# A change to a kernel

A Trainium2 kernel in raw Bass. Each change is traced through the code before it is run; then its result is given, and at the end why.

## The inputs

From the reference program:

~~~python
D_MODEL = 2048
BATCH = 1
SEQ = 256
DEPTH = 2
DEC_BATCH = 8
DEC_SEQ = 8
PAST_LEN = 2048
PAGE_SIZE = 128
BRANCH = D_MODEL // 2
N_BRANCH = 3
A_HEADS = 16
A_KV_HEADS = 4
A_HEAD_DIM = BRANCH // A_HEADS
A_GROUP = A_HEADS // A_KV_HEADS
WINDOW = 128
ROPE_THETA = 10000.0
POOL_WINDOWS = (2, 4, 8, 16)
POOL_GROUPS = 4
POOL_GROUP_DIM = BRANCH // POOL_GROUPS
POOL_HIST = 15
C_HEADS = 4
C_KEY = BRANCH // 2
C_DK = C_KEY // C_HEADS
C_DV = BRANCH // C_HEADS
C_GATE_RANK = 16
C_GATE_TAU = 16.0
GLA_CHUNK = 64
EPS = 1e-6
SPLITS = (BRANCH, A_KV_HEADS * A_HEAD_DIM, A_KV_HEADS * A_HEAD_DIM, BRANCH,
          BRANCH, BRANCH,
          C_KEY, C_KEY, BRANCH, C_GATE_RANK, BRANCH,
          N_BRANCH * D_MODEL)
IN_COLS = sum(SPLITS)
kernel_name = 'hybrid_swa_pool_gla_gated_step'
_drawn_inputs = setup_inputs
def setup_inputs(seed: int = 0) -> dict:
    key = jax.random.key(seed)
    ks = jax.random.split(key, 20)
    f32 = jnp.float32
    nrm = lambda k, shape: jax.random.normal(k, shape, dtype=f32)
    return {
        'x_prompt': nrm(ks[0], (BATCH, SEQ, D_MODEL)),
        'x_sample': nrm(ks[1], (DEC_BATCH, DEC_SEQ, D_MODEL)),
        'cache_a_k': nrm(ks[2], (DEPTH, DEC_BATCH, WINDOW, A_KV_HEADS, A_HEAD_DIM)),
        'cache_a_v': nrm(ks[3], (DEPTH, DEC_BATCH, WINDOW, A_KV_HEADS, A_HEAD_DIM)),
        'state_pool': nrm(ks[4], (DEPTH, DEC_BATCH, POOL_HIST, BRANCH)),
        'state_gla': nrm(ks[5], (DEPTH, DEC_BATCH, C_HEADS, C_DK, C_DV)),
        'norm_g': 1.0 + 0.02 * nrm(ks[6], (DEPTH, D_MODEL)),
        'w_in': nrm(ks[7], (DEPTH, D_MODEL, IN_COLS)) * D_MODEL ** -0.5,
        'q_norm_g': 1.0 + 0.02 * nrm(ks[8], (DEPTH, A_HEAD_DIM)),
        'k_norm_g': 1.0 + 0.02 * nrm(ks[9], (DEPTH, A_HEAD_DIM)),
        'sinks': nrm(ks[10], (DEPTH, A_HEADS)),
        'w_pool': nrm(ks[11], (DEPTH, POOL_GROUPS, POOL_GROUP_DIM, POOL_GROUP_DIM)) * POOL_GROUP_DIM ** -0.5,
        'pool_scale': 1.0 + 0.02 * nrm(ks[12], (DEPTH, BRANCH)),
        'w_gate_lr': nrm(ks[13], (DEPTH, C_GATE_RANK, C_KEY)) * C_GATE_RANK ** -0.5,
        'b_gate': 0.1 * nrm(ks[14], (DEPTH, C_KEY)),
        'gla_norm_g': 1.0 + 0.02 * nrm(ks[15], (DEPTH, C_DV)),
        'w_branch': nrm(ks[16], (DEPTH, N_BRANCH, BRANCH, D_MODEL)) * BRANCH ** -0.5,
        'w_out': nrm(ks[17], (DEPTH, D_MODEL, D_MODEL)) * D_MODEL ** -0.5,
    }
def setup_inputs(seed=0):
    import zlib
    import numpy as np
    out = dict(_drawn_inputs(seed))
    spreads = {}
    factors = {'q_norm_g': 58.575, 'sinks': 32.271, 'pool_scale': 7.561, 'gla_norm_g': 6.427}
    for name, (base, spread) in spreads.items():
        noise = np.random.default_rng([zlib.crc32(name.encode()), seed]).standard_normal(out[name].shape)
        drawn = base * np.exp(spread * noise) if base else spread * noise
        out[name] = __import__('jax').numpy.asarray(drawn.astype(out[name].dtype))
    for name, factor in factors.items():
        out[name] = (out[name] * factor).astype(out[name].dtype)
    return out
~~~

## The kernel

This version passes the check below. Parts that the changes do not touch are left out, as marked.

~~~python
from contextlib import ExitStack
import concourse.bass as bass
from concourse import mybir
F32 = mybir.dt.float32
F32R = mybir.dt.float32r
BF16 = mybir.dt.bfloat16
U8 = mybir.dt.uint8
ALU = mybir.AluOpType
ACT = mybir.ActivationFunctionType
AX = mybir.AxisListType
P = 128
DEPTH = 2
D = 2048
BRANCH = 1024
SEQ = 256
NB = 8
TS = 8
SMP = NB * TS
# ... lines 19 to 23 left out
HD = 64
GH = 4
DK = 128
# ... lines 27 to 35 left out
IN_BEATS = LR_BEATS + 4 * N_IN
PAIRS = D // 256
MIX_BEATS = PAIRS * 3 * 6
OUT_BEATS = PAIRS * 4
BEATS = IN_BEATS + MIX_BEATS + OUT_BEATS
# ... lines 41 to 62 left out
DIFF_HI = {38: 0, 42: 1, 46: 2, 50: 3}
POOL_AT = (41, 44, 48, 52)
def near_chunks(k):
# ... lines 66 to 71 stand in the diff
        at.setdefault(beat, []).append((name, k, banks))
    put(10, "gate", 0, (0, 1, 2, 3))
    for k in range(8):
        put(19 + 2 * k, "level", k, (k % 2,))
    for k in range(4):
        put(22 + 4 * k, "v_turn_prompt", k, (3,))
        put(23 + 4 * k, "v_turn_sample", k, (3,))
    put(38, "k_turn", 0, (0, 1, 2))
    for k in range(4):
        put(POOL_AT[k], "pool", k, (2, 3))
    put(42, "first_chunk", 0, (0, 1, 2, 3))
    put(45, "second_chunk", 0, (0, 1, 2, 3))
    for k in range(8):
        put(SAMPLE_AT[k], "sample_gla", k, (0, 1, 3))
    put(67, "sample_out", 0, (2,))
    for k in range(2):
        put(70 + k, "gla_norm", k, (0, 1))
    put(72, "k_norm", 0, (2, 3))
# ... lines 90 to 124 stand in the diff
ROPE_END.update({82 + 4 * k: ("q_norm", k) for k in range(1, 4)})
TAKE = {g: first_beat(g) + 3 for g in range(N_IN)}
TAKE.update({g: first_beat(g) + 4 for g in range(G_CZ, G_AZ + 1)})
TAKE.update({27: 115, 28: 118})
# ... lines 129 to 132 left out
def squares_at(beat):
    return {2: (0, 1, 2), 3: (3, 4, 5), 4: (6, 7)}.get(beat, ())
def scored_at(beat):
    return any(n in ("scores", "sample_scores") for n, _, _ in STEPS.get(beat, ()))
TAKEN_AT = {b: g for g, b in TAKE.items()}
GATED = [g for g in range(N_IN) if G_BZ <= g < G_K or g >= G_CZ]
def gated_at(beat, stage):
    wait = {G_AZ: 3}
    return [g for g in GATED if TAKE[g] + wait.get(g, 0) + stage == beat and g != GATED[-1]]
# ... lines 142 to 145 left out
def slot_banks(j):
    return BANKS[("scores", j)]
def trunk(nc, ins, outs):
    with ExitStack() as ctx:
        def sem(name):
            return ctx.enter_context(nc.semaphore(name))
        top = [nc.sbuf_base + 64 - nc.sbuf_base % 64]
        def place(name, shape, dt=F32, at=None):
            size = {F32: 4, F32R: 4, BF16: 2, U8: 1}[dt]
            for s in shape[1:]:
                size *= s
            if at is None:
                at = top[0]
                top[0] += -(-size // 64) * 64
            return nc.alloc_sbuf_tensor_at(name, shape, dt, offset=at)
# ... lines 161 to 167 left out
        part_b, part_c, part_a = br0, br0 + 16 * T1, br0 + 32 * T1
# ... lines 169 to 171 left out
        for n, at in ((BR_B, part_b), (BR_C, part_c), (BR_A, part_a)):
# ... lines 173 to 186 left out
        rstd = place("rstd", [P, TOK])
        ta0 = top[0]
        ta = place("ta", [P, 2, TOK])
# ... lines 190 to 196 stand in the diff
        att_p = place("att_p", [P, 2, 512])
        probs0_at = top[0]
        probs0 = place("probs0", [P, 768])
        probs1 = place("probs1", [P, 768], at=att0)
# ... lines 201 to 205 left out
        o_ab = place("o_ab", [P, 8, TOK], at=mix0 + 8 * T1)
# ... lines 207 to 213 left out
        EXT = HIST + SEQ + NB * (HIST + TS)
# ... lines 215 to 238 left out
        cq = place("cq", [P, GH, TOK], at=part_a)
        ck = place("ck", [P, GH, TOK], at=part_a + 4 * T1)
        cb = place("cb", [P, GH, TOK], at=part_a + 8 * T1)
        lev_q = place("lev_q", [P, GH, TOK], at=part_a + 12 * T1)
# ... lines 243 to 249 stand in the diff
        side = ctx.enter_context(nc.psum_tensor("side", [P, 4, 512], F32))
        rms_psum = side[:, 0, 0:TOK]
        raw_in = [sem(f"raw_in{i}") for i in range(RAWS)]
# ... lines 253 to 258 left out
        step_done = sem("step_done")
        vec_done = sem("vec_done")
        act_done = sem("act_done")
# ... lines 262 to 264 left out
        exps_done = sem("exps_done")
# ... lines 266 to 270 left out
        squares_hi = sem("squares_hi")
        params_in = sem("params_in")
        rms_done = sem("rms_done")
        x_hi_ready = sem("x_hi_ready")
        consts_in = sem("consts_in")
        x_in = [sem(f"x_in{j}") for j in range(8)]
        hist_in = sem("hist_in")
        w_pool_in = sem("w_pool_in")
        pool_w_hi = sem("pool_w_hi")
        pool_diff_hi = sem("pool_diff_hi")
        w_gate_in = sem("w_gate_in")
        state_in = [sem(f"state_in{i}") for i in range(STATES)]
# ... lines 283 to 293 left out
        marks = {}
        def wait_mark(e, *key):
            s, v = marks[key]
            e.wait_ge(s, v)
        class Counted:
# ... lines 299 to 307 left out
            def mark(self, *key):
                marks[key] = (self.s, self.value())
# ... lines 310 to 343 left out
        def _(dve):
# ... lines 345 to 351 left out
            def split_lo_to(Q):
                while lo_next[0] <= min(Q, BEATS * DEPTH - 1):
                    split_lo(lo_next[0])
                    lo_next[0] += 1
# ... lines 356 to 366 left out
            def wait_step(l, name, k):
                dve.wait_ge(step_done, N_STEPS * l + STEP_NO[(name, k)] + 1)
# ... lines 369 to 425 left out
            def pool_pair(l, gi, G, end):
# ... lines 427 to 430 left out
                for t in range(2):
# ... lines 432 to 434 left out
                    last = dve.tensor_tensor(out, ps[:, t, SEQ:TOK].rearrange("p (b t) -> p b t", t=TS),
# ... lines 436 to 438 left out
                last.then_inc(main_free, 1)
                settle_group(G)
                marks[("ext_full", l, gi)] = (main_free, G + 1)
                src, step = ext, 1
                for i in range(gi + 1):
# ... lines 444 to 446 left out
                    src, step = dst, 2 * step
# ... lines 448 to 476 left out
            def gate_product(l, g):
# ... lines 478 to 480 left out
                dve.wait_ge(gate_sigmoid, len(GATED) * l + GATED.index(g) + 1)
# ... lines 482 to 488 left out
            def gate_low(l, g):
                n, o, i = gated_parts(g)
                dve.wait_ge(gated_hi, len(GATED) * l + GATED.index(g) + 1)
# ... lines 492 to 516 left out
            def level_prep(l, k):
                B = LEVELS[k - 1]
                e4, n = segs(lev_e, B)
                b4, _ = segs(cb, B)
# ... lines 521 to 525 left out
            def level_scale(l, k):
                B = LEVELS[k - 1]
# ... lines 528 to 531 left out
            def level_take(l, k):
                wait_step(l, "level", k)
                B = LEVELS[k - 1]
# ... lines 535 to 543 left out
            def near_take(l, k):
                wait_step(l, "level", k)
                B = LEVELS[k - 1] if k else 0
# ... lines 547 to 656 left out
            def rope_end(l, name, k):
# ... lines 658 to 661 left out
                if name == "q_norm":
                    for t in range(2):
                        for i in range(2):
                            rows = slice(HD * i, HD * i + HD)
                            v(dve.tensor_copy(q_s[rows, k // 2, :, i, 2 * (k % 2) + t, :],
                                              q_a[rows, 2 * k + t, SEQ:TOK].rearrange("p (b t) -> p b t", t=TS)))
# ... lines 668 to 674 stand in the diff
                late = p2[:, :, 0:256]
                early = p2[:, :, 256:384]
                sink = par[:, l, R_SINK + 2 * j:R_SINK + 2 * j + 2]
                for i in range(2):
                    v(dve.tensor_tensor_reduce(late[:, i], side[:, b0 + i, 0:256], amask_p[:, :], HD ** -0.5,
                                               sink[:, i:i + 1], ALU.add, ALU.max, small[:, i:i + 1]))
                    v(dve.tensor_tensor_reduce(early[:, i], side[:, b0 + i, 256:384], amask_p[:, 128:256], HD ** -0.5,
                                               sink[:, i:i + 1], ALU.add, ALU.max, small[:, 2 + i:3 + i]))
                v.settle()
                v(dve.tensor_scalar(small[:, 4:8], small[:, 0:4], -1.0, None, ALU.mult))
                for i in (0, 2):
                    v(dve.tensor_tensor(small[:, 8 + i:10 + i], sink, small[:, i:i + 2], ALU.subtract))
# ... lines 687 to 696 stand in the diff
                for i in range(2):
                    v(dve.tensor_scalar(late[:, i], late[:, i], small[:, 16 + i:17 + i], None, ALU.mult))
                    v(dve.tensor_scalar(early[:, i], early[:, i], small[:, 18 + i:19 + i], None, ALU.mult))
# ... lines 700 to 706 stand in the diff
                p3 = p[:, 0:384].rearrange("p (b k) -> p b k", b=2)
                new = amask_s[:, 128 + 2 * k * SMP:128 + 2 * (k + 1) * SMP].rearrange("p (b k) -> p b k", b=2)
                for b in range(2):
                    v(dve.tensor_tensor_reduce(p3[:, b, 0:128], s3[:, b, 0:128], amask_s[:, 0:128], HD ** -0.5,
                                               col(l, R_SSINK), ALU.add, ALU.max, small[:, 2 + b:3 + b]))
                v.settle()
                for b in range(2):
                    v(dve.tensor_tensor_reduce(p3[:, b, 128:192], s3[:, b, 128:192], new[:, b], HD ** -0.5,
                                               small[:, 2 + b:3 + b], ALU.add, ALU.max, small[:, b:b + 1]))
                v.settle()
                v(dve.tensor_scalar(small[:, 4:6], small[:, 0:2], -1.0, None, ALU.mult))
                v.settle()
                v(dve.tensor_scalar(small[:, 8:10], small[:, 4:6], col(l, R_SSINK), None, ALU.add))
# ... lines 720 to 728 stand in the diff
                for i in range(2):
                    v(dve.tensor_scalar(p3[:, i], p3[:, i], small[:, 16 + i:17 + i], None, ALU.mult))
# ... lines 731 to 743 stand in the diff
                        sample_softmax(l, k)
            def vector_part(l, beat):
                if l == 0:
# ... lines 747 to 759 left out
                if beat == LR_AT + 1:
# ... lines 761 to 765 left out
                    marks[("lr", l, 0)] = (main_free, GROUPS * l + LR_GROUP + 1)
# ... lines 767 to 775 left out
                if beat - 1 in SQUARES_AT:
                    dve.wait_ge(squares_hi, 5 * l + sorted(SQUARES_AT).index(beat - 1) + 1)
# ... lines 778 to 896 left out
            for l in range(DEPTH):
                last_layer = l == DEPTH - 1
                for beat in range(IN_BEATS):
                    Q = BEATS * l + beat
# ... lines 901 to 905 left out
                        diff_low(l, 3)
                    split_lo_to(Q + 2)
# ... lines 908 to 914 stand in the diff
                v.mark("branches", l, 0)
                for j in range(PAIRS):
# ... lines 917 to 928 left out
        def _(act):
# ... lines 930 to 945 left out
            def split_hi_to(Q):
                while hi_next[0] <= min(Q, BEATS * DEPTH - 1):
                    split_hi(hi_next[0])
                    hi_next[0] += 1
            def split_hi(Q, halves=(0, 1)):
                for s in halves:
# ... lines 952 to 958 left out
                    if LR_AT <= Q % BEATS < LR_AT + LR_BEATS:
                        act.activation(rank_columns(Q, half, 0), rank_source(Q, half), ACT.Copy).then_inc(hi_ready, 1)
                        continue
                    act.activation(w_hi[Q % HIS][:, half], raw[Q % RAWS][:, half], ACT.Copy).then_inc(hi_ready, 1)
            def wait_step(l, name, k):
                act.wait_ge(step_done, N_STEPS * l + STEP_NO[(name, k)] + 1)
# ... lines 965 to 995 left out
            def ext_fill(l, gi):
# ... lines 997 to 1001 left out
                for t in range(2):
                    a(act.activation(ext[:, t, 0:HIST], hist[:, 2 * gi + t, 0:HIST], ACT.Copy))
                    last = act.activation(
# ... lines 1005 to 1018 left out
            def gate_high(l, g):
# ... lines 1020 to 1022 left out
                act.activation(br_hi[n][:, i:i + 2, :], ta[:, :, :], ACT.Copy).then_inc(gated_hi, 1)
# ... lines 1024 to 1037 left out
            def scalar_part(l, beat):
# ... lines 1039 to 1049 left out
                if beat in POOL_W_HI:
# ... lines 1051 to 1054 left out
                    act.activation(w_pool_hi[k % 2][:, :, :], w_pool[:, 2 * k:2 * k + 2, :], ACT.Copy).then_inc(pool_w_hi, 1)
                if beat in DIFF_HI:
# ... lines 1057 to 1060 left out
                    act.activation(diff_hi[:, :, :], diff[:, :, :], ACT.Copy).then_inc(pool_diff_hi, 1)
                if TAKEN_AT.get(beat, G_CZ) < G_CZ:
                    gate_take(l, TAKEN_AT[beat])
                for name, k, banks in sorted(STEPS.get(beat, ()), key=lambda step: step[0] in ("scores", "sample_scores")):
# ... lines 1065 to 1081 left out
                    elif name == "k_turn":
                        wait_step(l, name, k)
                        for c in range(2):
                            a(act.activation(ko_tok[:, c, :], side[:, c, :], ACT.Copy))
                        a(act.activation(ko_tok[0:SMP, 2, :], side[0:SMP, 2, :], ACT.Copy))
                        a.settle()
                        a.mark(name, l, k)
                    elif name == "first_chunk":
                        wait_step(l, name, k)
                        a(act.activation(s1[:, :, :], side[:, 0:2, :].rearrange("p b (h n) -> p (b h) n", h=2), ACT.Copy))
                        a(act.activation(o_c[:, :, 0:P], side[:, 2:4, :].rearrange("p b (c n) -> p (b c) n", c=4),
                                         ACT.Copy))
                        a.mark(name, l, k)
                    elif name == "second_chunk":
                        wait_step(l, name, k)
                        a(act.activation(o_c[:, :, P:SEQ], side[:, 0:2, :].rearrange("p b (c n) -> p (b c) n", c=4),
                                         ACT.Copy))
                        a.mark(name, l, k)
                    elif name == "sample_gla" and k % GH == GH - 1:
                        half = k // GH
                        wait_step(l, name, k)
                        a(act.activation(o_tok[:, half, :], side[:, 3, 256 * half:256 * half + 256], ACT.Copy))
                        a.mark("sample_tok", l, half)
                    elif name == "sample_out":
                        wait_step(l, name, k)
                        a(act.activation(o_c[:, :, SEQ:TOK], side[:, 2, :].rearrange("p (c n) -> p c n", c=8), ACT.Copy))
                        a.settle()
                        a.mark(name, l, k)
                    elif name == "gla_norm":
                        wait_step(l, name, k)
                        if k:
                            vec("gla_scaled", l, 0)
# ... lines 1114 to 1121 stand in the diff
                    elif name == "kv_turn":
                        wait_step(l, name, k)
                        act.wait_ge(s2_out, 16 * l + 16)
                        a(act.activation(v_tok[:, 0:2, :], side[:, 2, :].rearrange("p (c n) -> p c n", c=2), ACT.Copy))
# ... lines 1126 to 1132 stand in the diff
                            lo, n = ((0, 256), (384, 256), (256, 128), (640, 128))[i]
                            a(act.activation(p[:, lo:lo + n], p[:, lo:lo + n], ACT.Exp, bias=small[:, 4 + i:5 + i],
                                             accum_out=small[:, 12 + i:13 + i]))
# ... lines 1136 to 1154 stand in the diff
                            a(act.activation(p[:, 192 * i:192 * i + 192], p[:, 192 * i:192 * i + 192], ACT.Exp,
                                             bias=small[:, 4 + i:5 + i], accum_out=small[:, 12 + i:13 + i]))
                        act.activation(small[:, 20:22], small[:, 8:10], ACT.Exp).then_inc(exps_done, 1)
# ... lines 1158 to 1164 stand in the diff
                    elif name == "sample_pv" and k == 3:
                        wait_step(l, name, k)
                        give(act.activation(o_ab[:, :, SEQ:TOK], side[:, 2, :].rearrange("p (c n) -> p c n", c=8),
                                            ACT.Copy))
                        marks[(name, l, k)] = (act_given, given[0])
                for g in gated_at(beat, 1):
                    gate_high(l, g)
                if TAKEN_AT.get(beat, 0) >= G_CZ:
                    gate_take(l, TAKEN_AT[beat])
                if beat in STACK_AT:
                    n = STACK_AT.index(beat)
                    half = n % 2
                    rows = slice(32 * half, 32 * half + 32)
                    if n < 2:
                        a(act.activation(k_stack[0:32, half, :], ko_tok[rows, 2, :], ACT.Copy))
                        last = act.activation(k_stack[32:64, half, :], ko_tok[rows, 2, :], ACT.Copy)
                    else:
                        a(act.activation(v_stack[half][rows, :], v_gla[rows, 2, :], ACT.Copy))
                        last = act.activation(v_stack[half][64:96, :], v_gla[rows, 2, :], ACT.Copy)
                    last.then_inc(stack_hi, 1)
                for k in range(1, 8):
                    if beat == 17 + 2 * k:
                        B = LEVELS[k - 1]
# ... lines 1188 to 1191 left out
                if beat == 34:
                    vec("level", l, 7)
                    act.wait_ge(level_k, 7 * l + 7)
                    a(act.activation(edge[:, :, 0:2], cb[:, :, 0:SEQ].rearrange("p h (a b) -> p h a b", b=P)[:, :, :, P - 1],
                                     ACT.Exp))
                    a(act.activation(edge[:, :, 2:], cb[:, :, SEQ:TOK].rearrange("p h (a b) -> p h a b", b=TS)[:, :, :, TS - 1],
# ... lines 1198 to 1202 left out
                if beat in SQUARES_AT:
# ... lines 1204 to 1207 left out
                    act.activation(sq_hi[:, :, :], tc[:, :, :], ACT.Copy).then_inc(squares_hi, 1)
# ... lines 1209 to 1217 left out
            for l in range(DEPTH):
                for beat in range(IN_BEATS):
                    Q = BEATS * l + beat
# ... lines 1221 to 1235 left out
        def _(sp):
            for Q in range(BEATS * DEPTH):
# ... lines 1238 to 1244 left out
                for name, k, _ in STEPS.get(Q % BEATS - RAWS, ()):
                    if name in ("k_norm", "q_norm"):
                        wait_mark(sp, "normed", Q // BEATS, (name, k))
# ... lines 1248 to 1259 left out
        def _(pool):
# ... lines 1261 to 1276 left out
            for l in range(DEPTH):
# ... lines 1278 to 1282 left out
                if l:
                    pool.wait_ge(half_used, last_half(l - 1, BEATS - 1))
# ... lines 1285 to 1289 left out
                for k in range(1, 8):
                    B = LEVELS[k - 1]
# ... lines 1292 to 1323 left out
                s, n = marks[("taken", l, G_V)]
                pool.wait_ge(s, n)
                load(outs["v_new"][l], tb[:, :, P:SEQ], kv_out)
                wait_mark(pool, "kv_turn", l, 0)
                load(outs["new_v_s"][l, :, WINDOW - TS:WINDOW, :], v_tok[0:SMP, 2, :], kv_out)
                for j in range(8):
                    slot = (ta, tb)[j % 2]
# ... lines 1331 to 1336 left out
                    load(slot[:, :, :], ins["x_pairs"][j] if l == 0 else ins["y_mid"][j], res_in[j % 2])
# ... lines 1338 to 1346 left out
            pool.wait_ge(window_out, 32 * DEPTH)
        @block.tensor
# ... lines 1349 to 1357 stand in the diff
                        s = ORDER[m % N_STEPS]
                        if b in BANKS[s]:
                            ll = l + (m // N_STEPS)
                            if ll >= 0 and s in READ_BY:
                                for key in READ_BY[s]:
                                    wait_mark(pe, key[0], ll, key[1])
                            break
            READ_BY = {("gate", 0): [("gate_in", 0)], ("k_turn", 0): [("k_turn", 0)],
                       ("first_chunk", 0): [("first_chunk", 0)],
                       ("second_chunk", 0): [("second_chunk", 0), ("second_state", 0)],
                       ("kv_turn", 0): [("kv_turn", 0)], ("k_norm", 0): [("head_ms", ("k_norm", 0))]}
            for k in range(8):
                READ_BY[("level", k)] = [("att", k)]
                READ_BY[("sample_gla", k)] = [("sample_state", k)]
# ... lines 1372 to 1382 stand in the diff
            for k in range(4):
                READ_BY[("v_turn_prompt", k)] = [("v_turn_prompt", k)]
                READ_BY[("v_turn_sample", k)] = [("v_turn_sample", k)]
                READ_BY[("pool", k)] = [("pooled", k)]
                READ_BY[("q_norm", k)] = [("head_ms", ("q_norm", k))]
# ... lines 1388 to 1393 stand in the diff
                return pe.matmul(out, lhsT, rhs, start=start, stop=stop)
            def turn(out, src):
                return pe.transpose(out, src, ident[0:src.shape[0], 0:src.shape[0]])
            def rank_products(Q, G, k0, first, last):
                out = main[:, 2 * (G % 2), 0:TOK]
                for s in range(2):
                    pe.wait_ge(lo_ready, Q * 2 + (s + 1))
                    for kk in range(4):
                        k, c = k0 + 4 * s + kk, 512 * s + P * kk
                        both = w_hi[Q % HIS][:, c:c + P]
                        mm(out, both, xg_hi[:, k, :], first and s == 0 and kk == 0, False)
                        ins_ = mm(out, both, xg_lo[:, k, :], False, last and s == 1 and kk == 3)
                    ins_.then_inc(half_used, 1)
            def block_products(Q, G, tiles, hi, lo, k0, first, last, opening=None):
                base = 2 * (G % 2)
                for s in range(2):
# ... lines 1410 to 1414 left out
                    if Q == BEATS * DEPTH - 1:
                        pairs.sort(key=lambda pair: pair[1])
                    for kk, t in pairs:
# ... lines 1418 to 1420 left out
                        st = first and s == 0 and kk == 0
                        sp_ = last and s == 1 and kk == 1
# ... lines 1423 to 1428 left out
            def side_step(l, name, k, banks):
                free_banks(l, (name, k))
                wm = lambda *key: wait_mark(pe, *key)
                if name == "gate":
# ... lines 1433 to 1435 left out
                    for h in range(GH):
                        rows = slice(2 * RANK * h, 2 * RANK * h + 2 * RANK)
                        last = mm(side[:, h, 0:TOK], w_gate[rows, :], ta[rows, 0, :])
                elif name == "level":
# ... lines 1440 to 1447 left out
                    if k < NEAR:
                        w = near_width(k)
                        for c in range(near_chunks(k)):
                            for h in range(GH):
                                for j in range(4 if c < 2 else 2):
# ... lines 1453 to 1457 left out
                                    last = mm(side[32 * j:32 * j + 32, banks[0], at:at + w], kk[:, h, lo:lo + 32], q)
                    else:
                        B = LEVELS[k - 1]
                        for h in range(GH):
                            for c in range(2):
# ... lines 1463 to 1465 left out
                                last = mm(side[64 * c:64 * c + 64, banks[0], 64 * h:64 * h + 64], keys, q)
                elif name == "v_turn_prompt":
                    wm("taken", l, G_CV + k)
                    for c in range(2):
                        for t in range(2):
                            last = turn(side[:, 3, 256 * c + P * t:256 * c + P * t + P],
                                        o_c[:, 2 * k + t, P * c:P * c + P])
                elif name == "v_turn_sample":
                    for t in range(2):
                        last = turn(side[0:SMP, 3, P * t:P * t + P], o_c[:, 2 * k + t, SEQ:TOK])
                elif name == "k_turn":
                    wm("carry", l, 0)
                    for h in range(GH):
                        for c in range(2):
                            turn(side[:, c, DK * h:DK * h + DK], lev_k[:, h, P * c:P * c + P])
                        last = turn(side[0:SMP, 2, DK * h:DK * h + DK], lev_k[:, h, SEQ:TOK])
                elif name == "pool":
                    wm("pool_w", l, k)
                    wm("diff_low", l, k)
                    for t in range(2):
                        out, cols = side[:, 2 + t, 0:TOK], slice(P * t, P * t + P)
                        for c in range(2):
                            mm(out, w_pool_hi[k % 2][:, c, cols], diff_hi[:, c, :], c == 0, False)
                            mm(out, w_pool_hi[k % 2][:, c, cols], diff_lo[:, c, :], False, False)
                            last = mm(out, w_pool_lo[:, 2 * k + c, cols], diff_hi[:, c, :], False, c == 1)
                elif name == "first_chunk":
# ... lines 1492 to 1497 left out
                    for c in range(8):
                        last = mm(side[:, 2 + c // 4, P * (c % 4):P * (c % 4) + P], v_gla[:, 0, P * c:P * c + P],
                                  att_p[:, 0, P * (c // 2):P * (c // 2) + P])
                elif name == "second_chunk":
# ... lines 1502 to 1506 left out
                    for h in range(GH):
                        last = mm(side[:, 2 + h // 2, 256 * (h % 2):256 * (h % 2) + 256],
                                  ko_tok[:, 1, DK * h:DK * h + DK], v_gla[:, 1, DV * h:DV * h + DV])
                elif name == "sample_gla":
# ... lines 1511 to 1521 left out
                    for b in range(4):
                        last = mm(side[:, b // 2, 256 * (b % 2):256 * (b % 2) + 256], k_sel[0:96, b, :],
                                  v_stack[half][0:96, DV * h:DV * h + DV])
                elif name == "sample_out":
# ... lines 1526 to 1532 left out
                    for half in range(2):
                        for c in range(2):
                            out = o4[:, :, c, 32 * half:32 * half + 32].rearrange("p h (j t) -> p h j t", j=4)
                            last = pe.matmul(out, o_tok[:, half, P * c:P * c + P], pick, start=False, stop=True,
                                             skip_group_check=True)
                elif name == "gla_norm":
                    wm("squares", l, k)
                    for i in range(2):
                        mm(side[:, i, 0:TOK], ones_r[:, :], squares_r[k][:, 2 * i + 1, :], True, False)
                        last = mm(side[:, i, 0:TOK], ones_r[:, :], squares_r[k][:, 2 * i, :], False, True)
                elif name in ("k_norm", "q_norm"):
                    wm("squares_low", l, (name, k))
                    for t in range(2):
                        mm(side[:, 2 + t, 0:TOK], head_ones_r[:, :], sq_hi[:, t, :], True, False)
                        last = mm(side[:, 2 + t, 0:TOK], head_ones_r[:, :], sq_lo[:, t, :], False, True)
                elif name == "kv_turn":
                    wm("taken", l, G_V)
                    for t in range(2):
                        for c in range(2):
                            turn(side[:, 2, 256 * c + P * t:256 * c + P * t + P], tb[:, t, P * c:P * c + P])
                        last = turn(side[0:SMP, 3, P * t:P * t + P], tb[:, t, SEQ:TOK])
                elif name == "scores":
                    wm("roped", l, ("q_norm", k // 2))
                    kt = k // 4
                    for i in range(2):
                        rows = slice(HD * i, HD * i + HD)
                        mm(side[:, banks[i], 0:256], q_a[rows, k, P:SEQ], k_a[rows, kt, 0:SEQ])
                    for i in range(2):
                        rows = slice(HD * i, HD * i + HD)
                        last = mm(side[:, banks[i], 256:384], q_a[rows, k, 0:P], k_a[rows, kt, 0:P])
                elif name == "p_turn":
                    wm("probs", l, k)
# ... lines 1565 to 1575 stand in the diff
                            rows = slice(HD * i, HD * i + HD)
                            v_kv = v_tok[:, block % 2, HD * kv:HD * kv + HD]
                            p_t = p[:, 384 * i + P * block:384 * i + P * block + P]
                            out = side[rows, banks[0 if block == 2 else 1], 384:512]
                            last = mm(out, v_kv, p_t, block != 1, block != 0)
                elif name == "sample_scores":
                    pe.wait_ge(caches_in, 32 * l + 32)
                    for b in range(2):
                        queries = [q_s[:, i, 2 * k + b, :, :, :].rearrange("p j g t -> p (j g t)") for i in range(2)]
                        out = [side[64 * i:64 * i + 64, banks[0], 192 * b:192 * b + 192] for i in range(2)]
                        for i in range(2):
                            mm(out[i][:, 0:WINDOW], queries[i], cache_k[:, i, 2 * k + b, :])
                        for i in range(2):
# ... lines 1589 to 1601 stand in the diff
                            n = TS * (2 * k + b)
                            out = o4[kv % 2][:, 4 * (kv // 2):4 * (kv // 2) + 4, n:n + TS]
                            pe.matmul(out, cache_v[:, 2 * k + b, HD * kv:HD * kv + HD],
# ... lines 1605 to 1607 left out
                    for kv in range(KVH):
                        n = TS * 2 * k
                        out = o4[kv % 2][:, 4 * (kv // 2):4 * (kv // 2) + 4, n:n + 2 * TS]
                        last = pe.matmul(out.rearrange("p j (b t) -> p j b t", b=2), v_tok[0:SMP, 2, HD * kv:HD * kv + HD],
                                         both[:, kv], start=False, stop=True, skip_group_check=True)
                last.then_inc(step_done, 1)
# ... lines 1614 to 1617 left out
            for _ in range(WARM):
                mm(side[:, 3, 0:P], ones[:, :], ones[:, :])
            for l in range(DEPTH):
                for beat in range(IN_BEATS):
                    Q = BEATS * l + beat
# ... lines 1623 to 1642 left out
                Q = BEATS * l + IN_BEATS
# ... lines 1644 to 1780 left out
~~~

## The check

Each version is built for the chip and then run in the instruction-level simulator with its race detector on. The run must end, and the outputs must be finite and agree with the reference within bounds. A version can fail by a data race, a semaphore race, a deadlock, NaN or inf, wrong values, a read of memory that it has not written, or a refusal by the build. The simulator fills memory that was never written with NaN and refuses most reads of bytes that still belong to an earlier tile. The race detector takes semaphore waits and drains, with what follows from them, as order. Queue order serves between TensorE's matmuls and transposes, except in the row-tile case below; on another engine it does not order a compute instruction's write after an earlier compute instruction's read, whatever the distance. It also counts as data races, when nothing orders them, two engines on one PSUM bank and 32-partition quadrant, reads included; two matmuls from different row tiles of one tiling mode into one bank and quadrant; and two Pool instructions in which different Q7 cores both read or both write the same 16 partitions, the cores being counted from each operand's start partition. A wait on an engine's compute instruction covers its earlier compute instructions. Most reads of SBUF or PSUM bytes last written under another tensor's name are refused, padding included.

## Change 1, to the kernel above

~~~diff
--- before.py
+++ after.py
@@ -66,6 +66,8 @@
     return 3 if k <= 3 else 2
 def near_width(k):
     return 16 if k else 32
+SCORES_AT = (83, 87, 91, 95, 95, 99, 99, 103)
+SAMPLE_SCORES_AT = (103, 103, 107, 107)
 def side_steps():
     at = {}
     def put(beat, name, k, banks):
@@ -90,35 +92,39 @@
     put(75, "kv_turn", 0, (2, 3))
     for k in range(4):
         put(79 + 4 * k, "q_norm", k, (2, 3))
-    first = [83 + 4 * j if j < 3 else 93 + 2 * (j - 3) for j in range(8)]
-    own = [(0, 1) if j < 3 or j % 2 == 0 else (2, 3) for j in range(8)]
+    own = [(0, 1) if j < 3 or j in (3, 5) else (2, 3) for j in range(8)]
     for j in range(8):
-        put(first[j] + 4, "pv", j, own[j] if j == 7 else (2, 3) if own[j] == (0, 1) else (0, 1))
+        put(SCORES_AT[j] + 4, "pv", j, (2, 3) if own[j] == (0, 1) else (0, 1))
     for k in range(4):
-        put(107 + 2 * k, "sample_pv", k, (2,))
+        put(SAMPLE_SCORES_AT[k] + 4, "sample_pv", k, (2,))
+    for k in range(4):
+        put(SAMPLE_SCORES_AT[k], "sample_scores", k, (k % 2,))
     for j in range(8):
-        put(first[j], "scores", j, own[j])
+        put(SCORES_AT[j], "scores", j, own[j])
+    for j in range(8):
+        put(SCORES_AT[j] + (2 if j < 3 else 3), "p_turn", j, own[j])
     for k in range(4):
-        put(103 + 2 * k, "sample_scores", k, (k % 2,))
-    for j in range(8):
-        put(first[j] + 2, "p_turn", j, own[j])
-    for k in range(4):
-        put(105 + 2 * k, "sample_p_turn", k, (k % 2,))
+        put(SAMPLE_SCORES_AT[k] + 3, "sample_p_turn", k, (k % 2,))
     return at
 STEPS = side_steps()
 ORDER = [(n, k) for b in sorted(STEPS) for n, k, _ in STEPS[b]]
 BANKS = {(n, k): banks for b in STEPS for n, k, banks in STEPS[b]}
 STEP_NO = {s: i for i, s in enumerate(ORDER)}
 N_STEPS = len(ORDER)
-def beat_mate(j):
+def beat_mates(j):
     for at in STEPS.values():
         if ("pv", j) in [(n, k) for n, k, _ in at]:
-            for n, k, banks in at:
-                if n in ("p_turn", "q_norm") and banks == BANKS[("pv", j)]:
-                    return n, k
-    return None
-PV_MATE = {beat_mate(j): j for j in range(8)}
-PV_MATE.pop(None, None)
+            return [(n, k) for n, k, banks in at
+                    if n in ("q_norm", "scores", "sample_scores") and set(banks) <= set(BANKS[("pv", j)])]
+PV_MATES = {j: beat_mates(j) for j in range(8)}
+MATE_PV = {step: j for j in range(8) for step in PV_MATES[j]}
+SCORED = [s for s in ORDER if s[0] in ("scores", "sample_scores")]
+SLOT = {("scores", j): j % 2 for j in range(8)}
+SLOT.update({("sample_scores", k): (0, 2, 0, 1)[k] for k in range(4)})
+def probs_at(beat):
+    now = [(n, k) for n, k, _ in STEPS.get(beat, ()) if (n, k) in SLOT]
+    last = [(n, k) for n, k, _ in STEPS.get(beat - 1, ()) if (n, k) in SLOT]
+    return last[1:] + now[:1]
 SQUARES_AT = {70: ("k_norm", 0)}
 SQUARES_AT.update({77 + 4 * k: ("q_norm", k) for k in range(4)})
 ROPE_END = {75: ("k_norm", 0), 81: ("q_norm", 0)}
@@ -190,7 +196,7 @@
         tb = place("tb", [P, 2, TOK])
         tc = place("tc", [P, 2, TOK])
         att_s = place("att_s", [P, GH * SMP])
-        smalls = [place(f"small{i}", [P, 32]) for i in range(2)]
+        smalls = [place(f"small{i}", [P, 32]) for i in range(3)]
         edge = place("edge", [P, GH, 2 + NB])
         q_s = place("q_s", [P, 2, NB, 2, 4, TS])
         att0 = top[0]
@@ -243,7 +249,7 @@
         state = place("state", [P, STATES, 4, DV], at=part_a)
         cache_k = place("cache_k", [P, 2, NB, WINDOW], at=part_a)
         cache_v = place("cache_v", [P, NB, KVH * HD], at=part_a + 8192)
-        probs = [probs0, probs1]
+        probs = [probs0, probs1, place("probs2", [P, 512], at=part_a + 16384)]
         near = place("near", [P, 3, GH, 32], at=probs0_at)
         q_pad = place("q_pad", [P, GH * (P + TS)], at=probs0_at)
         main = ctx.enter_context(nc.psum_tensor("main", [P, 4, 512], F32))
@@ -668,7 +674,8 @@
                     v.settle()
                 v.mark("roped", l, (name, k))
             def prompt_softmax(l, j):
-                p, small = probs[j % 2], smalls[j % 2]
+                slot = SLOT[("scores", j)]
+                p, small = probs[slot], smalls[slot]
                 b0, b1 = slot_banks(j)
                 wait_step(l, "scores", j)
                 p2 = p[:, :].rearrange("p (h k) -> p h k", h=2)
@@ -687,10 +694,11 @@
                 v.settle()
                 v.mark("masked", l, j)
             def prompt_probs(l, j):
-                p, small = probs[j % 2], smalls[j % 2]
+                slot = SLOT[("scores", j)]
+                p, small = probs[slot], smalls[slot]
                 p2 = p[:, :].rearrange("p (h k) -> p h k", h=2)
                 late, early = p2[:, :, 0:256], p2[:, :, 256:384]
-                dve.wait_ge(exps_done, 12 * l + j + 1)
+                dve.wait_ge(exps_done, 12 * l + SCORED.index(("scores", j)) + 1)
                 tt(small[:, 16:20], small[:, 12:16], small[:, 20:24], ALU.add)
                 v(dve.reciprocal(small[:, 16:20], small[:, 16:20]))
                 v.settle()
@@ -700,7 +708,8 @@
                 v.settle()
                 v.mark("probs", l, j)
             def sample_softmax(l, k):
-                p, small = probs[k % 2], smalls[k % 2]
+                slot = SLOT[("sample_scores", k)]
+                p, small = probs[slot], smalls[slot]
                 b0, = BANKS[("sample_scores", k)]
                 wait_step(l, "sample_scores", k)
                 s3 = side[:, b0, 0:384].rearrange("p (b k) -> p b k", b=2)
@@ -720,9 +729,10 @@
                 v.settle()
                 v.mark("sample_masked", l, k)
             def sample_probs(l, k):
-                small = smalls[k % 2]
-                p3 = probs[k % 2][:, 0:384].rearrange("p (b k) -> p b k", b=2)
-                dve.wait_ge(exps_done, 12 * l + 8 + k + 1)
+                slot = SLOT[("sample_scores", k)]
+                small = smalls[slot]
+                p3 = probs[slot][:, 0:384].rearrange("p (b k) -> p b k", b=2)
+                dve.wait_ge(exps_done, 12 * l + SCORED.index(("sample_scores", k)) + 1)
                 tt(small[:, 16:18], small[:, 12:14], small[:, 20:22], ALU.add)
                 v(dve.reciprocal(small[:, 16:18], small[:, 16:18]))
                 v.settle()
@@ -731,13 +741,16 @@
                 v.settle()
                 v.mark("sample_probs", l, k)
             def vector_probs(l, beat):
-                for name, k, _ in STEPS.get(beat, ()):
+                for name, k in probs_at(beat):
                     if name == "scores":
                         prompt_probs(l, k)
                     elif name == "sample_scores":
                         sample_probs(l, k)
             def vector_softmax(l, beat):
-                for name, k, _ in STEPS.get(beat, ()):
+                scored = [(n, k) for n, k, _ in STEPS.get(beat, ()) if (n, k) in SLOT]
+                for name, k in scored:
+                    if len(scored) > 1 and (name, k) == scored[-1]:
+                        split_lo_to(BEATS * l + beat + 3)
                     if name == "scores":
                         prompt_softmax(l, k)
                     elif name == "sample_scores":
@@ -908,7 +921,7 @@
                     if scored_at(beat):
                         vector_softmax(l, beat)
                         split_lo_to(Q + 3)
-                        vector_probs(l, beat)
+                    vector_probs(l, beat)
                     vector_part(l, beat)
                     if beat in ROPE_END:
                         rope_end(l, *ROPE_END[beat])
@@ -1114,8 +1127,8 @@
                         marks[("gla_ms", l, k)] = inverse_root(tb[:, :, :], side[:, 0:2, 0:TOK], 1.0 / DV)
                     elif name in ("k_norm", "q_norm"):
                         wait_step(l, name, k)
-                        if (name, k) in PV_MATE:
-                            wait_step(l, "pv", PV_MATE[(name, k)])
+                        if (name, k) in MATE_PV:
+                            wait_step(l, "pv", MATE_PV[(name, k)])
                         if name == "k_norm":
                             vec("gla_scaled", l, 1)
                         marks[("head_ms", l, (name, k))] = inverse_root(tb[:, :, :], side[:, 2:4, 0:TOK], 1.0 / HD)
@@ -1126,7 +1139,7 @@
                         a(act.activation(v_tok[0:SMP, 2, :], side[0:SMP, 3, 0:256], ACT.Copy))
                         a.mark(name, l, k)
                     elif name == "scores":
-                        p, small = probs[k % 2], smalls[k % 2]
+                        p, small = probs[SLOT[(name, k)]], smalls[SLOT[(name, k)]]
                         use_exp()
                         vec("masked", l, k)
                         for i in range(4):
@@ -1136,19 +1149,18 @@
                         act.activation(small[:, 20:24], small[:, 8:12], ACT.Exp).then_inc(exps_done, 1)
                     elif name == "p_turn":
                         wait_step(l, name, k)
-                        a(act.activation(probs[k % 2][:, :].rearrange("p (h k) -> p h k", h=2),
+                        a(act.activation(probs[SLOT[("scores", k)]][:, :].rearrange("p (h k) -> p h k", h=2),
                                          side[:, banks[0]:banks[0] + 2, 0:384], ACT.Copy))
                         a.mark(name, l, k)
                     elif name == "pv":
                         wait_step(l, name, k)
-                        for mate, j in PV_MATE.items():
-                            if j == k:
-                                wait_step(l, *mate)
+                        for mate in PV_MATES[k]:
+                            wait_step(l, *mate)
                         a(act.activation(o_ab[:, k, 0:SEQ].rearrange("p (c t) -> p c t", c=2),
                                          side[:, banks[0]:banks[0] + 2, 384:512], ACT.Copy))
                         a.mark(name, l, k)
                     elif name == "sample_scores":
-                        p, small = probs[k % 2], smalls[k % 2]
+                        p, small = probs[SLOT[(name, k)]], smalls[SLOT[(name, k)]]
                         use_exp()
                         vec("sample_masked", l, k)
                         for i in range(2):
@@ -1158,7 +1170,7 @@
                     elif name == "sample_p_turn":
                         wait_step(l, name, k)
                         s3 = side[:, banks[0], :].rearrange("p (b n) -> p b n", b=4)
-                        p3 = probs[k % 2][:, 0:512].rearrange("p (b n) -> p b n", b=4)
+                        p3 = probs[SLOT[("sample_scores", k)]][:, 0:512].rearrange("p (b n) -> p b n", b=4)
                         a(act.activation(p3[:, 0:2, :], s3[:, 0:2, :], ACT.Copy))
                         a(act.activation(p3[0:SMP, 2:4, :], s3[0:SMP, 2:4, :], ACT.Copy))
                         a.mark(name, l, k)
@@ -1349,9 +1361,9 @@
         def _(pe):
             def free_banks(l, step):
                 i = STEP_NO[step]
-                if step in [("pv", j) for m, j in PV_MATE.items() if m[0] == "q_norm"]:
+                if step[0] == "pv" and "q_norm" in [n for n, _ in PV_MATES[step[1]]]:
                     return
-                if step[0] == "p_turn" and step in PV_MATE:
+                if step in MATE_PV and step[0] != "q_norm":
                     return
                 for b in BANKS[step]:
                     for m in range(i - 1, i - 1 - N_STEPS, -1):
@@ -1372,11 +1384,6 @@
                 READ_BY[("scores", k)] = [("masked", k)]
                 READ_BY[("p_turn", k)] = [("p_turn", k)]
                 READ_BY[("pv", k)] = [("pv", k)]
-            for (name, k), j in PV_MATE.items():
-                if name == "p_turn":
-                    READ_BY[("p_turn", k)].append(("pv", j))
-                else:
-                    READ_BY[("pv", j)].append(("head_ms", (name, k)))
             READ_BY[("sample_gla", GH - 1)].append(("sample_tok", 0))
             READ_BY[("sample_gla", 7)].append(("sample_tok", 1))
             READ_BY[("sample_out", 0)] = [("sample_out", 0)]
@@ -1388,6 +1395,11 @@
                 READ_BY[("sample_scores", k)] = [("sample_masked", k)]
                 READ_BY[("sample_p_turn", k)] = [("sample_p_turn", k)]
             READ_BY[("sample_pv", 3)] = [("sample_pv", 3)]
+            for (name, k), j in MATE_PV.items():
+                if name == "q_norm":
+                    READ_BY[("pv", j)].append(("head_ms", (name, k)))
+                else:
+                    READ_BY[(name, k)].append(("pv", j))
             for k in range(2):
                 READ_BY[("gla_norm", k)] = [("gla_ms", k)]
             def mm(out, lhsT, rhs, start=True, stop=True):
@@ -1565,11 +1577,11 @@
                     for i in range(2):
                         for c in range(3):
                             last = turn(side[:, banks[i], P * c:P * c + P],
-                                        probs[k % 2][:, 384 * i + P * c:384 * i + P * c + P])
+                                        probs[SLOT[("scores", k)]][:, 384 * i + P * c:384 * i + P * c + P])
                 elif name == "pv":
                     wm("p_turn", l, k)
                     wm("kv_turn", l, 0)
-                    p = probs[k % 2]
+                    p = probs[SLOT[("scores", k)]]
                     for block in range(3):
                         for i in range(2):
                             kv = 2 * (k // 4) + i
@@ -1589,13 +1601,13 @@
                             last = mm(out[i][:, WINDOW:], queries[i], k_a[:, i, SEQ:TOK])
                 elif name == "sample_p_turn":
                     wm("sample_probs", l, k)
-                    p = probs[k % 2]
+                    p = probs[SLOT[("sample_scores", k)]]
                     for b in range(2):
                         turn(side[:, banks[0], P * b:P * b + P], p[:, 192 * b:192 * b + WINDOW])
                         last = turn(side[0:SMP, banks[0], 256 + P * b:384 + P * b], p[:, 192 * b + WINDOW:192 * b + 192])
                 elif name == "sample_pv":
                     wm("sample_p_turn", l, k)
-                    p = probs[k % 2]
+                    p = probs[SLOT[("sample_scores", k)]]
                     o4 = [side[HD * i:HD * i + HD, 2, :].rearrange("p (j t) -> p j t", j=8) for i in range(2)]
                     for b in range(2):
                         for kv in range(KVH):
~~~

### Trace

**Step 1, the hunks.**
- Timetable: `SCORES_AT` and `SAMPLE_SCORES_AT` pair the score steps. Banks change through `own`, and p_turn moves to +3 for j >= 3.
- `PV_MATES`/`MATE_PV` replace `PV_MATE`. `SCORED`, `SLOT` and `probs_at` are new.
- `smalls` grows to three. `probs2` [P,512] sits at part_a + 16384.
- DVE: slots come from `SLOT`, exps_done indices from `SCORED`, and a `split_lo_to(... + 3)` runs before the last paired softmax. `vector_probs` runs on every beat.
- ACT: slots, and pv waits for every mate.
- PE: `free_banks` skips mates that are not q_norm. `READ_BY` is extended, and slots change in p_turn, pv and the sample steps.

**Step 2, the timetable by hand.** Put order inside a beat is q_norm, pv, sample_pv, sample_scores, scores, p_turn, sample_p_turn.
- 87: q_norm2 (2,3), pv0 (2,3), scores1 (0,1).
- 95: pv2 (2,3), scores3 (0,1), scores4 (2,3).
- 98: p_turn3 (0,1), p_turn4 (2,3).
- 99: pv3 (2,3), pv4 (0,1), scores5 (0,1), scores6 (2,3).
- 102: p_turn5, p_turn6.
- 103: pv5 (2,3), pv6 (0,1), sample_scores0 (0), sample_scores1 (1), scores7 (2,3).
- 106: p_turn7 (2,3), sample_p_turn0 (0), sample_p_turn1 (1).
- 107: pv7 (0,1), sample_pv0 and 1 (2), sample_scores2 (0), sample_scores3 (1).
- 110: sample_p_turn2, 3. 111: sample_pv2, 3.

Mates: pv0 q_norm2; pv1 q_norm3; pv2 scores4; pv3 scores6; pv4 scores5; pv5 scores7; pv6 sample_scores0, 1; pv7 sample_scores2, 3.

**Step 3, exps_done.** `SCORED` is scores0..6, sample0, sample1, scores7, sample2, sample3: twelve entries. ACT's sort key is stable and keeps that order at 103. sample_scores0 waits for 12l + 8 and scores7 for 12l + 10. The counts match.

**Step 4, slots.** Does a softmax overwrite probabilities that PE still reads? At 95, scores4 writes slot 0, which pv2 reads. pv2 precedes scores4 on PE, and `wait_step(l, "scores", j)` covers it. At 99, scores5 writes slot 1 after pv3. At 103, sample0 takes slot 0 after pv6, sample1 takes slot 2, and scores7 takes slot 1 after pv5. At 107, sample2 takes slot 0 after sample_pv0, and sample3 takes slot 1 after pv7. Each is closed by the step order and that wait.

**Step 5, probs2.** cache_v is NB * KVH * HD * 4 = 8 * 256 * 4 = 8192 bytes per partition, so it ends at part_a + 16384. probs2 takes 2048 bytes from there, to 18432; T1 (by lev_q's offset, GH * TOK * 4 = 4 * T1) is 1280, and the part's 16 * T1 is 20480. Its 0:384 columns are written by the masked reductions before Exp. sample_p_turn writes 0:256 and, on 64 rows, 256:512, before sample_pv. The later branch-A writers are left out, but cache_v in the same part must live until beat 111, beyond slot 2's last read at 107.

**Step 6, PE writes into shared banks.** scores5 skips `free_banks` through `if step in MATE_PV and step[0] != "q_norm"`. pv4 just before it waited for p_turn5's predecessor users of banks 0 and 1: walking back from pv4, p_turn5 holds both banks, and its ACT copy is awaited. pv writes columns 384:512, scores 0:384, so no bytes overlap. pv contracts over 128 rows and scores over 64-row tiles, which are different tiling modes, and inside scores each bank receives one row tile only. The start flag clears bits in the whole bank, but pv's sums are complete by then and scores never accumulate.

At 102, p_turn5 finds scores5 and waits for `("masked", 5)` and `("pv", 4)`. At 106, sample_p_turn0 waits for sample_masked 0 and pv6. Write-after-read is guarded.

**Step 7, who reads the shared banks?** In the old scheme the mates were q_norm and p_turn, and both are read by ACT, as is pv, so one engine read each shared bank. The new mates are scores and sample_scores, which DVE reads. Take beat 99, banks 0 and 1.

ACT, pv4: `wait_step(l, name, k)`, then `for mate in PV_MATES[k]: wait_step(l, *mate)`, which is scores5. Then it reads `side[:, banks[0]:banks[0] + 2, 384:512]`, banks 0 and 1 on all partitions.

DVE, scores5: `wait_step(l, "scores", j)`, then `tensor_tensor_reduce(late[:, i], side[:, b0 + i, 0:256], ...)`, b0 = 0, banks 0 and 1 on all partitions.

Both are released by the same step_done value, that of scores5 (ACT also by scores6's, through pv3). Is DVE ordered after the ACT copy? The new `split_lo_to(BEATS * l + beat + 3)` stands only before the last of the pair, scores6, so it cannot protect scores5. The printed `prompt_softmax` has no wait on act_done or on `("pv", 4)`. An earlier wait is not likely to cover it either, since the ACT copy starts only after scores5.

Is ACT ordered after DVE? ACT's wait on `("masked", 5)` is in the scores branch, which the sort puts after both pv branches. PE waits for nothing of softmax5 between scores5 and scores6. Neither direction is ordered.

The Trainium skill's PSUM page says that ScalarE and VectorE on one bank and quadrant collide even when both read and the columns are disjoint. The check counts this as a data race.

**Step 8, the same pattern elsewhere.** At 95, scores4 against pv2 on banks 2 and 3 is separated only by the split. Whether hi_ready of Q + 3 comes after the pv2 copy on ACT is in lines left out. At 103, sample_scores0 comes first on DVE and reads bank 0 while ACT reads pv6 in banks 0 and 1. At 107, sample_scores2 stands likewise against pv7. These carry the same missing edge.

**Step 9, deadlock.** DVE now needs ACT's split of Q + 3 before `masked` of the last paired step. If ACT split only after all its Exps, the two would lock. ACT's `split_hi_to` call sites are left out, so this stays open and is not assumed.

**Step 10, vector_probs on every beat.** `probs_at(96)` gives scores4, and `probs_at(104)` gives sample1 and scores7. p_turn4 at 98 and sample_p_turn1 at 106 follow them, so every step is served once and in time.

**Step 11, weighing.** Slots, counts and PE's write guards hold. The read-read collision of DVE's softmax5 with ACT's pv4 copy lacks an order in either direction on every schedule, and recurs at 103 and 107. The possible lock through the split rests on unseen lines and ranks below it. The forecast is a data race on a PSUM bank.

Verdict before the run: it fails with a data race (chance of passing: 10 in 100).

### Result

The version failed with a data race.

~~~text
PsumBankConflict: PSUM bank conflict (core 0): DVE READ(side) and the earlier Activation READ(side) both use PSUM bank 6, partitions 0-31, and nothing orders them: the earlier instruction is Activation instruction #374 and engine DVE is only synchronized with Activation instructions through #373.
Prior Instruction I-5788 : ACT Activation wait:S[step_done]>=52 out=[dt.float32@o_ab_98_set+640:[[2560, 128], [1, 256]]] in=[dt.float32@side_set+1408:[[2048, 128], [512, 2], [1, 128]], 0, 1, 0] func=ActivationFunctionType.Copy  update:S[act_done]++1
Current Instruction I-1199 : DVE TENSOR_TENSOR_REDUCE_ADD_MAX wait:S[step_done]>=52 out=[dt.float32@probs0_91_set:[[768, 128], [1, 256]], dt.float32@small0_85_set:[[32, 128], [1, 1]]] in=[dt.float32@side_set+1024:[[2048, 128], [1, 256]], dt.bfloat16@amask_p_73_set:[[256, 128], [1, 256]], dt.float32@par_76_set+26:[[98, 128], [1, 1]], 0.125] isa_opcode=174 verify=True op_name=TENSOR_TENSOR_REDUCE_ADD_MAX rd1_en=True subdim=0 shape=CustomDveShape.TTSS imm2=0.0 row=1 perf_max=0 stateful=False 
~~~

## Trying a fix

Step 8 found it, through step 7's missing edge. Bank 6 is side bank 2 at beat 95. Activation #374 is pv2's copy (o_ab+640, side+1408); the DVE read at side+1024 into probs0 is scores4. Both wait for step_done 52; the split orders only through #373.

~~~diff
--- before.py
+++ after.py
@@ -1157,4 +1157,8 @@
                         for mate in PV_MATES[k]:
                             wait_step(l, *mate)
+                            if mate[0] == "scores":
+                                vec("masked", l, mate[1])
+                            elif mate[0] == "sample_scores":
+                                vec("sample_masked", l, mate[1])
                         a(act.activation(o_ab[:, k, 0:SEQ].rearrange("p (c t) -> p c t", c=2),
                                          side[:, banks[0]:banks[0] + 2, 384:512], ACT.Copy))
~~~

Each pv copy now follows the softmax reads of all its mates, which closes beats 95, 99, 103 and 107. PE already holds later writers until both readers finish. The risk is deadlock: masked6 needs the split of Q + 3. The message puts that split at or before #373, ahead of the copy, and no masked mark needs an Exp of its own beat. Left-out lines keep some doubt. Chance of passing: 84 in 100.

The patched version passed the check.

The run confirms that the fault is gone and that no deadlock follows; it was not run on a chip. The patch cures it: ACT copies after DVE's masked reads. It gives up overlap: at 99 the pv3 copy waits for masked6, holding back scores5's Exp, and at 103 masked7 holds back both sample Exps. "the split orders only through #373" is likely, but guesses at left-out lines. No run tested each mate's wait alone.

## Why change 1 failed

The rule is the check's: two engines on one PSUM bank and quadrant need an order, reads included. Before the change scores4 was on banks (0,1) at beat 95, and pv2's mate was p_turn3, which ACT reads too. A chip would be harmed if the reads overlap: the Trainium skill's PSUM page measures status 1004 and wrong data.

The trace in hindsight. The forecast was right. Step 7 decided it: two readers released by one step, with no edge between them. The run stopped at the beat 95 pair, which step 8 had listed but left open on unseen lines; the result settles that the split does not cover pv2.

Step 6 is false in "walking back from pv4, p_turn5 holds both banks": p_turn5 comes later, at 102. The walk passes pv3 and p_turn4 on (2,3) and finds p_turn3.

Step 9 rested on left-out `split_hi_to` calls. The patched version keeps the split before the last paired softmax and ends, so no lock arises there. The further collisions of steps 7 and 8 (99, 103, 107) were not reached by the failing run; the patched version guards every such mate with its masked mark.

To carry over. When a retiming lets two PSUM steps share a bank and a 32-partition quadrant, list which engine reads each one: if ScalarE reads one and VectorE the other, look for an order between the two reads, direct or through other waits, even on disjoint columns, because both waiting for the same TensorE step gives none.
